# A change to a kernel

A Trainium2 kernel in Tile for eight cores. Each change is traced through the code before it is run; then its result is given, and at the end why.

## The inputs

From the reference program:

~~~python
D_MODEL = 1024
BATCH = 1
SEQ = 256
DEPTH = 2
HEAD_DIM = 64
A_HEADS = 4
A_WIDTH = A_HEADS * HEAD_DIM
B_WIDTH = 256
SHORT_CONV = 3
C_WIDTH = 256
CONF_CONV = 31
D_Q_HEADS = 8
D_KV_HEADS = 2
D_GROUP = D_Q_HEADS // D_KV_HEADS
D_WIDTH = D_Q_HEADS * HEAD_DIM
D_KV_WIDTH = D_KV_HEADS * HEAD_DIM
WINDOW = 128
Q_BLOCK = 128
N_BRANCH = 4
REL_BUCKETS = 32
REL_MAX_DIST = 128
PLE_DIM = 256
D_FF = 2816
EPS = 1e-6
NEG_INF = -1e30
A_QKV_END = 3 * A_WIDTH
A_F_END = A_QKV_END + A_HEADS
B_END = A_F_END + 3 * B_WIDTH
C_END = B_END + 2 * C_WIDTH
D_END = C_END + D_WIDTH + 2 * D_KV_WIDTH
N_IN = D_END + N_BRANCH * D_MODEL
kernel_name = 'hybrid_gated_parallel_mixer'
_drawn_inputs = setup_float32
def setup_float32(seed: int = 0) -> dict:
    key = jax.random.key(0)
    ks = iter(jax.random.split(key, 48))
    def nrm(shape, scale):
        return scale * jax.random.normal(next(ks), shape, jnp.float32)
    def gain(shape):
        return 1.0 + nrm(shape, 0.05)
    D, F = D_MODEL, D_FF
    return {
        'x': nrm((BATCH, SEQ, D), 1.0),
        'p': nrm((DEPTH, BATCH, SEQ, PLE_DIM), 1.0),
        'ffn1_norm_pre': gain((DEPTH, D)),
        'ffn1_w_gu': nrm((DEPTH, D, 2 * F), D ** -0.5),
        'ffn1_w_down': nrm((DEPTH, F, D), F ** -0.5),
        'ffn1_norm_post': gain((DEPTH, D)),
        'mix_norm_pre': gain((DEPTH, D)),
        'w_in': nrm((DEPTH, D, N_IN), D ** -0.5),
        'b_forget': 3.0 + nrm((DEPTH, A_HEADS), 1.0),
        'b_gate': nrm((DEPTH, N_BRANCH * D), 0.1),
        'conv_short': nrm((DEPTH, SHORT_CONV, B_WIDTH), SHORT_CONV ** -0.5),
        'conv_dw': nrm((DEPTH, CONF_CONV, C_WIDTH), CONF_CONV ** -0.5),
        'conv_dw_bias': nrm((DEPTH, C_WIDTH), 0.02),
        'conv_ln_gain': gain((DEPTH, C_WIDTH)),
        'conv_ln_bias': nrm((DEPTH, C_WIDTH), 0.02),
        'attn_sinks': nrm((DEPTH, D_Q_HEADS), 0.5),
        'rel_bias': nrm((REL_BUCKETS, D_Q_HEADS), 0.5),
        'w_br_a': nrm((DEPTH, A_WIDTH, D), A_WIDTH ** -0.5),
        'w_br_b': nrm((DEPTH, B_WIDTH, D), B_WIDTH ** -0.5),
        'w_br_c': nrm((DEPTH, C_WIDTH, D), C_WIDTH ** -0.5),
        'w_br_d': nrm((DEPTH, D_WIDTH, D), D_WIDTH ** -0.5),
        'w_o': nrm((DEPTH, D, D), D ** -0.5),
        'mix_norm_post': gain((DEPTH, D)),
        'ffn2_norm_pre': gain((DEPTH, D)),
        'ffn2_w_gu': nrm((DEPTH, D, 2 * F), D ** -0.5),
        'ffn2_w_down': nrm((DEPTH, F, D), F ** -0.5),
        'ffn2_norm_post': gain((DEPTH, D)),
        'ple_norm_gate': gain((DEPTH, D)),
        'w_ple_gate': nrm((DEPTH, D, D), D ** -0.5),
        'w_ple': nrm((DEPTH, PLE_DIM, D), PLE_DIM ** -0.5),
        'ple_norm_post': gain((DEPTH, D)),
    }
def setup_float32(seed=0):
    import zlib
    import numpy as np
    out = dict(_drawn_inputs(seed))
    spreads = {}
    factors = {'conv_dw_bias': 2.863, 'conv_ln_bias': 6.015, 'attn_sinks': 8.0, 'ple_norm_gate': 6.13}
    for name, (base, spread) in spreads.items():
        noise = np.random.default_rng([zlib.crc32(name.encode()), seed]).standard_normal(out[name].shape)
        drawn = base * np.exp(spread * noise) if base else spread * noise
        out[name] = __import__('jax').numpy.asarray(drawn.astype(out[name].dtype))
    for name, factor in factors.items():
        out[name] = (out[name] * factor).astype(out[name].dtype)
    return out
def setup_inputs():
    return {k: jnp.asarray(v).astype(jnp.bfloat16) for k, v in setup_float32(0).items()}
~~~

## The kernel

This version passes the check below. Parts that the changes do not touch are left out, as marked.

~~~python
import math
import numpy as np
import ml_dtypes
import concourse.bass as bass
from concourse import mybir
BF = mybir.dt.bfloat16
F32 = mybir.dt.float32
I32 = mybir.dt.int32
ALU = mybir.AluOpType
AF = mybir.ActivationFunctionType
AX = mybir.AxisListType
ALL = ("core_a", "core_b", "hbm")
D = 1024
FL = 352
A_F = 768
B0 = 772
C0 = B0 + 768
D0 = C0 + 512
G0 = D0 + 768
# ... lines 20 to 27 stand in the diff
        "ffn2_w_down": (None, ALL, None),
        "w_o": (None, ALL, None),
        "w_br_a": (None, None, ALL),
# ... lines 31 to 39 left out
def _consts():
    ident = np.eye(128, dtype=np.float32)
    j = np.arange(128)[:, None]
    kk = np.arange(256)[None, :]
# ... lines 44 to 65 left out
    return np.concatenate([ident, tri, mask, dm, oh, cj, sel], axis=1).astype(ml_dtypes.bfloat16)
def kernel(tc, ins, outs):
    nc = tc.nc
    V, S, P, T, SP = nc.vector, nc.scalar, nc.gpsimd, nc.tensor, nc.sync
    GROUPS = [list(range(8))]
    out = outs[0]
    from contextlib import ExitStack
    ctx = ExitStack()
    cst = ctx.enter_context(tc.tile_pool(name="cst", bufs=1))
    wp = ctx.enter_context(tc.tile_pool(name="wp", bufs=1))
# ... lines 76 to 82 stand in the diff
    pid = SP.partition_id()
    S.preload_act_table_set("natural_log_exp_and_others")
    xs = cst.tile([32, 1024], BF, name="xs")
    for h in range(2):
        SP.dma_start(out=xs[16 * h:16 * h + 16, :], in_=ins["x"][0, bass.ds(pid * 16 + 128 * h, 16), :])
    tab = nc.inline_tensor(_consts(), name="ktab")
    cid = cst.tile([128, 128], BF, name="cid")
    S.dma_start(out=cid[:], in_=tab[:, 0:128])
    grow0 = cst.tile([16, 128], BF, name="grow0")
    S.dma_start(out=grow0[:], in_=ins["ffn1_norm_pre"].rearrange("l (c p) -> (l c) p", p=128))
    ident = cid[:]
    cn = cst.tile([128, 1184], BF, name="cn")
    P.dma_start(out=cn[:, 128:1184], in_=tab[:, 128:1184])
    tri, cmask = cn[:, 128:384], cn[:, 384:512]
    dmask = cn[:, 512:544]
# ... lines 98 to 103 stand in the diff
        for v in out.shape:
            n *= v
        cost = n * x / 330e3
        acc = 0.0
        if len(bulk) >= 6:
            for prev, c in reversed(bulk):
                acc += c
                if acc >= WINDOW:
                    tc.add_manual_dep(d.ins, prev.ins.name,
                                      mybir.DependencyInfo(mybir.DependencyClass.Sync, mybir.DependencyReason.DATA),
# ... lines 114 to 119 stand in the diff
        for o, c in ((0, 0), (352, 2816)):
# ... lines 121 to 132 stand in the diff
        def lw(dst, n, off):
            ld(t[:, :, dst:dst + n], src[:, :, bass.ds(off, n)], 2.2)
        lw(T3, 32, pid * 32 + C0)
        lw(T3 + 32, 32, pid * 32 + (C0 + 256))
        lw(T3 + 64, 32, pid * 32 + (B0 + 256))
        lw(T3 + 96, 32, pid * 32 + (B0 + 512))
        lw(QK1, 64, pid * 64 + D0)
# ... lines 140 to 154 stand in the diff
        ld(t[:, 4:6, :], ins["w_br_a"][L].rearrange("(q b) n -> q b n", b=2))
        ld(t[:, 6:8, :], ins["w_br_b"][L].rearrange("(q b) n -> q b n", b=2))
        ld(t[:, 8:10, :], ins["w_br_c"][L].rearrange("(q b) n -> q b n", b=2))
        wbr[L] = t
# ... lines 159 to 176 stand in the diff
        def __init__(self, banks):
            self.free = [0.0, 0.0, 0.0]
            self.tasks, self.ev, self.seq = [], {}, 0
            self.banks = [0.0] * banks
        def add(self, gen, t, prio, parent=None):
            task = dict(gen=gen, t=t, prio=prio, req=None, parent=parent, kids=0, seq=self.seq, val=None)
            self.seq += 1
            self.tasks.append(task)
            self.step(task)
        def step(self, task):
            while True:
                try:
                    req = task["gen"].send(task["val"])
                except StopIteration:
                    self.tasks.remove(task)
                    p = task["parent"]
                    if p is not None:
                        p["kids"] -= 1
                        p["t"] = max(p["t"], task["t"])
                        if p["kids"] == 0:
                            p["req"] = ("go",)
                    return
                task["val"] = None
# ... lines 200 to 205 stand in the diff
                    task["req"] = ("join",)
                    task["kids"] = len(req[1])
                    for g in req[1]:
                        pr = task["prio"]
                        if isinstance(g, tuple):
                            g, pr = g[0], pr + g[1]
                        self.add(g, task["t"], pr, task)
                    return
                elif k == "give":
                    self.banks.append(task["t"])
                else:
                    task["req"] = req
                    return
        def start(self, task):
            r = task["req"]
            if r[0] == "join":
                return None
            if r[0] == "go":
                return task["t"]
            if r[0] == "wait":
                return max(task["t"], self.ev[r[1]]) if r[1] in self.ev else None
            if r[0] == "bank":
                return max(task["t"], min(self.banks)) if self.banks else None
            return max(task["t"], self.free[r[0]])
        def run(self):
            while self.tasks:
                best = None
                for task in self.tasks:
                    s0 = self.start(task)
                    if s0 is None:
                        continue
                    key = (s0, task["prio"], task["t"], task["seq"])
                    if best is None or key < best[0]:
                        best = (key, task)
                assert best is not None, [(k["req"], k["seq"]) for k in self.tasks]
                (s0, _, _, _), task = best
                r = task["req"]
                task["t"] = s0
                if r[0] == "bank":
                    self.banks.remove(min(self.banks))
                    task["val"] = pb.tile([128, 512], F32, name="bank")
                elif r[0] not in ("go", "wait"):
                    self.free[r[0]] = s0 + r[1]
                    task["t"] = s0 + r[1] + HOP
                self.step(task)
    def mm(n, cols=128):
        return (PE_, n * (cols / 1950.0 + 0.002))
    def act(n=128, ps=0):
        return (ACT_, 0.10 + n / 1200.0 + 0.02 * ps)
    def dve(n=128):
        return (DVE_, 0.07 + n / 960.0)
    BANK, GIVE = ("bank",), ("give",)
    EX = (2.6, 1.5)
    ones = cst.tile([128, 128], BF, name="ones")
    V.memset(ones[:], 1.0)
    onesD = cst.tile([128, 128], BF, name="onesD")
    V.memset(onesD[:], 1.0 / 256)
    nJ = cst.tile([128, 128], BF, name="nJ")
    V.memset(nJ[:], -1.0 / 256)
    epsb = cst.tile([128, 1], F32, name="epsb")
# ... lines 266 to 276 stand in the diff
        V.memset(t[:], 0.0)
        x4s.append(t)
        t = cst.tile([96, 264], BF, name=f"x3{L}")
        V.memset(t[:], 0.0)
        x3s.append(t)
        for h in range(2):
            t = cst.tile([128, 2, 128], BF, name=f"vp{L}{h}")
            V.memset(t[:], 0.0)
            vps[L, h] = t
    def gain(i, L):
        if i == 0:
            return g0[:, 8 * L:8 * L + 8].unsqueeze(2).broadcast_to([128, 8, 16])
        return gt[:, i, L, :].unsqueeze(2).broadcast_to([128, 8, 16])
    def bc(r, n=16):
        return r[:].unsqueeze(1).broadcast_to([128, 8, n])
    def ag(h, dst, src, pattern="R p f -> S p R f", sizes=None):
        with tc.collective(replica_groups=GROUPS, shared_outs=[dst], sems=1, stream=f"h{h}") as cc:
            (recv,) = cc.sems
            inc = cc.remote_dma_broadcast_einops(dst, src, remote_sem=recv, repeat=pattern, sizes=sizes)
            cc.wait_inc(recv, inc, acquire=[dst])
    def a2a(h, dst, src):
        with tc.collective(replica_groups=GROUPS, shared_outs=[dst], sems=1, stream=f"h{h}") as cc:
            (recv,) = cc.sems
            inc = cc.remote_dma_broadcast_einops(dst, src, remote_sem=recv, rearrange="R p S f -> S p R f")
            cc.wait_inc(recv, inc, acquire=[dst])
    hs = [None, None]
    def rstd(s, sq, o, n=16):
# ... lines 304 to 313 left out
    def pre_norm(h, gi, L, s, o, dst):
        hv = hs[h]
        sq = ap2.tile([128, 8, 16], BF, name=f"sq{h}")
        hg = ap2.tile([128, 8, 16], F32, name=f"hg{h}")
        yield act()
        S.activation(sq[:], hv[:], AF.Square)
        yield dve()
        V.tensor_tensor(hg[:], hv[:], gain(gi, L), ALU.mult)
        r = yield from rstd(s, sq, o)
        yield dve()
        first[h] = V.tensor_tensor(dst, hg[:], bc(r), ALU.mult)
    def gather_u(h, gi, L, s, o):
        u = ap2.tile([128, 8, 16], BF, name=f"u{h}")
        yield from pre_norm(h, gi, L, s, o, u[:])
        U = ap2.tile([128, 8, 8, 16], BF, name=f"U{h}", tag=f"U{h}")
        ag(h, U[:].rearrange("p r c t -> p r (c t)"), u[:].rearrange("p c t -> p (c t)"))
        yield ("set", ("U", h))
        yield ("lat", EX[L])
        return U
    def reduce_post(h, sA, gi, L, f):
        rv = ap2.tile([128, 8, 128], BF, name=f"rv{h}", tag=f"rv{h}")
        a2a(h, rv[:], sA[:].rearrange("p s c t -> p s (c t)"))
        yield ("lat", EX[L])
        yield mm(8)
        for r in range(8):
            T.matmul(f[:, 0:128], lhsT=ident, rhs=rv[:, r, :], start=(r == 0), stop=(r == 7))
        fv = f[:, 0:128].rearrange("p (c t) -> p c t", c=8)
        sq = ap2.tile([128, 8, 16], BF, name=f"sq{h}")
        yield act(128, 1)
        S.activation(sq[:], fv, AF.Square)
        fg = ap2.tile([128, 8, 16], F32, name=f"hg{h}")
        yield dve()
        V.tensor_tensor(fg[:], fv, gain(gi, L), ALU.mult)
        r = yield from rstd(f, sq, 128)
        t = ap2.tile([128, 8, 16], F32, name=f"pt{h}")
        yield dve()
        V.tensor_tensor(t[:], fg[:], bc(r), ALU.mult)
        hn = hp.tile([128, 8, 16], F32, name=f"h{h}")
        yield dve()
# ... lines 353 to 410 stand in the diff
            S.activation(e[0:n, :], e[0:n, :], AF.Ln, bias=1.0)
            yield act(w)
# ... lines 413 to 430 stand in the diff
    lng = cst.tile([128, 2, 2, 2], BF, name="lng")
    r4 = cst.tile([1, 4], BF, name="r4")
    rel = cst.tile([33, 1], BF, name="rel")
    V.memset(rel[32:33, :], 1.0)
    ps_ = cst.tile([32, 2, 256], BF, name="ps_")
    def small_loads_sp():
        for L in range(2):
            SP.dma_start(out=srow[4 * L:4 * L + 4, :],
                         in_=ins["b_gate"][L, :].rearrange("(b n) -> b n", b=4)[:, bass.ds(pid * 128, 128)])
        SP.dma_start(out=r4[:, 2:4], in_=ins["b_forget"].rearrange("l h -> h l")[bass.ds(pid // 2, 1), :])
        for L in range(2):
# ... lines 442 to 446 left out
    for L in range(2):
# ... lines 448 to 455 left out
    for L in range(2):
# ... lines 457 to 461 left out
    def small_loads(a, b, after=None):
# ... lines 463 to 468 left out
    st = cst.tile([128, 32], F32, name="st")
    cdw, csh, bm = [], [], []
    lnn = cst.tile([128, 2, 2, 2], F32, name="lnn")
    lnp = cst.tile([128, 2, 2, 2], F32, name="lnp")
    sc4 = cst.tile([128, 4], F32, name="sc4")
    pT = cst.tile([128, 2, 2, 32], BF, name="pT")
# ... lines 475 to 487 left out
    def prep_mix():
# ... lines 489 to 509 left out
        S.dma_start(out=scr[:].rearrange("(q i) -> q i", i=384), in_=tz[:])
        base = cst.tile([128, 256], BF, name="bmb")
        S.dma_start(out=base[:], in_=scr[127:127 + 128 * 383].rearrange("(q i) -> q i", i=383)[:, 0:256])
        for L in range(2):
# ... lines 514 to 528 left out
        for L in range(2):
# ... lines 530 to 534 left out
            bm.append(t)
        yield ("set", "prep")
    def prep_p():
        b = yield BANK
        yield mm(4, 32)
        for L in range(2):
            for k in range(2):
                o = 32 * (2 * L + k)
                T.matmul(b[:, o:o + 32], lhsT=ps_[:, L, 128 * k:128 * k + 128], rhs=cid[0:32, 0:32], start=True, stop=True)
        yield dve()
# ... lines 545 to 550 stand in the diff
            for k in range(2):
                T.matmul(b[:, 32 * m:32 * m + 32], lhsT=wpl[L][:, k, 128 * m:128 * m + 128], rhs=pT[:, L, k, :],
                         start=(k == 0), stop=(k == 1))
        bv = b[:, 0:256].rearrange("p (c t) -> p c t", c=8)
        sq = ap2.tile([128, 8, 32], BF, name="sqp")
        yield act(256)
        S.activation(sq[:], bv, AF.Square)
        pg = ap2.tile([128, 8, 32], F32, name="pgp")
        yield dve(256)
        V.tensor_tensor(pg[:], bv, gt[:, 7, L, :].unsqueeze(2).broadcast_to([128, 8, 32]), ALU.mult)
        r = yield from rstd(b, sq, 256, 32)
        t = cst.tile([128, 8, 32], F32, name=f"pn{L}")
        yield dve(256)
        V.tensor_tensor(t[:], pg[:], bc(r, 32), ALU.mult)
        yield GIVE
# ... lines 566 to 571 stand in the diff
        K = (h, L)
        nk = 128 * (h + 1)
        tb = yield BANK
        qb = yield BANK
        vb = yield BANK
        uc = ap2.tile([128, 8, 128], BF, name=f"uc{h}", tag=f"rv{h}")
# ... lines 578 to 581 left out
        kTs[h], lhs_[h] = kT, lh
        gth = ap2.tile([128, 4, 128], BF, name=f"gth{h}")
# ... lines 584 to 606 stand in the diff
            yield dve(512)
# ... lines 608 to 626 stand in the diff
                S.activation(e[:, 256 * q:256 * q + 256], e[:, 256 * q:256 * q + 256], AF.Ln, bias=1.0)
            for q in range(2):
                yield act(256)
                S.activation(gth[:].rearrange("p g t -> p (g t)")[:, 256 * q:256 * q + 256],
                             e[:, 256 * q:256 * q + 256], AF.Exp, scale=-1.0)
        def br_c():
            yield ("wait", ("T3", K))
            yield ("wait", "prepc")
            if h == 1:
                yield ("wait", ("glu", (0, L)))
# ... lines 637 to 650 left out
            cb = yield BANK
# ... lines 652 to 661 left out
            for s in range(2):
                T.matmul(cb[:, 128 * s:128 * s + 128], lhsT=cJ,
                         rhs=Yc[:, s, :], start=True, stop=False)
                T.matmul(cb[:, 128 * s:128 * s + 128], lhsT=nJ[:], rhs=Yc[:, 1 - s, :], start=False, stop=True)
            sqc = ap2.tile([128, 2, 128], BF, name=f"sqc{h}")
            yield act(256, 1)
            S.activation(sqc[:].rearrange("p s t -> p (s t)"), cb[:, 0:256], AF.Square)
            yield mm(2)
            for s in range(2):
                T.matmul(cb[:, 256:384], lhsT=onesD[:], rhs=sqc[:, s, :], start=(s == 0), stop=(s == 1))
            rb = ap2.tile([128, 128], F32, name=f"rb{h}")
            yield act(128, 1)
# ... lines 674 to 698 stand in the diff
            if h == 1:
                yield ("wait", ("xb", (0, L)))
            cgs = ap2.tile([32, 128], F32, name=f"cgs{h}")
            yield act(128, 1)
            S.copy(cgs[:], tb[64:96, 0:128])
            c = 128 * h + 2
            yield dve()
            V.tensor_tensor(x3[0:32, c:c + 128], cgs[:], tb[96:128, 0:128], ALU.mult)
            for j in range(1, 3):
                yield dve(64)
# ... lines 709 to 717 stand in the diff
            T.matmul(yps[0:32, 128:256], lhsT=csh[L][:], rhs=x3[:, 128 * h:128 * h + 128], start=True, stop=True)
            ybt = ap2.tile([32, 128], BF, name=f"ybt{h}")
            yield dve()
            V.tensor_tensor(ybt[:], yps[0:32, 128:256], bgs[:], ALU.mult)
            yield mm(1)
            T.matmul(yps[:, 0:128], lhsT=selB, rhs=ybt[:], start=True, stop=False)
            yield ("set", ("B", K))
        def qk():
            yield ("wait", ("K", K))
            yield act(128, 1)
            S.activation(qT[:], qb[:, 0:128], AF.Copy, scale=0.125)
            yield act(128, 1)
            S.copy(kT[:], qb[:, 128:256])
# ... lines 731 to 740 stand in the diff
            e = sm.tile([128, 1], F32, name="lf_e")
            yield act(8)
            S.activation(e[:], zm[:], AF.Exp)
            y = sm.tile([128, 1], F32, name="lf_y")
            yield act(8)
            S.activation(y[:], e[:], AF.Ln, bias=1.0)
            nlf = sm.tile([128, 1], F32, name="lf_n")
            yield dve(8)
            V.scalar_tensor_tensor(nlf[:], nz[:], 0.0, y[:], ALU.max, ALU.add)
            yield dve()
            V.tensor_scalar(lh[:, 0, :], ones[:], nlf[:], None, ALU.mult)
            yield dve()
            V.scalar_tensor_tensor(lh[:, 1, :], ones[:], nlf[:], lh[:, 0, :], ALU.mult, ALU.subtract)
# ... lines 754 to 764 stand in the diff
            yield ("wait", "prep" if br == "d" else ("lh", K))
            s = yield BANK
            x = 0 if br == "d" else 1
            if br == "d":
                n = nk + 1
                yield mm(3 * (h + 1))
                T.matmul(s[:, 0:n], lhsT=ident, rhs=bm[L][:, 256 - nk:257], start=True, stop=False)
            else:
                n = nk
# ... lines 774 to 785 left out
            pr = ap2.tile([128, 257], BF, name=f"pr{br}{h}")
# ... lines 787 to 806 left out
            yield ("wait", ("vp", K))
            yield ("wait", ("B", K) if br == "d" else ("D", K))
# ... lines 809 to 822 left out
        def free_qv():
            yield ("wait", ("xb", K))
            yield ("wait", ("glu", K))
            yield GIVE
            for k in ("vp", "lh", "B"):
                yield ("wait", (k, K))
            yield GIVE
        m4 = ap2.tile([128, 4, 128], BF, name=f"m4{h}")
        m1 = ap2.tile([128, 128], BF, name=f"m1{h}")
        bbs = {}
# ... lines 833 to 853 stand in the diff
        yield ("fork", [(pe(), 0), (ucopy(), 0), (br_c(), -1), (qk(), 0), (vv(), 0), (vcopy(), 0), (br_b(), 0), (attn(), 0),
                        (gates2(), 5), (free_qv(), 0), (fin(), 0)])
        bb = bbs["c"]
        yield mm(2)
# ... lines 858 to 882 stand in the diff
        S.activation(tg[:], pe[:], AF.Exp, scale=-1.0)
        yield mm(2)
        for e in range(2):
            T.matmul(b[:, 256 + 128 * e:384 + 128 * e], lhsT=tg[:, 128 * e:128 * e + 128], rhs=ident, start=True, stop=True)
        t = ap2.tile([128, 8, 16], F32, name=f"pt{h}")
        tv = b[:, 256:512].rearrange("p (e j t) -> p e j t", e=2, j=4)
        yield ("wait", f"pn{L}")
        for e in range(2):
            yield dve(64)
            V.tensor_tensor(t[:].rearrange("p (j e) t -> p e j t", e=2)[:, e], tv[:, e, :, 0:16],
                            pn[L][:, :, 16 * h:16 * h + 16].rearrange("p (j e) t -> p e j t", e=2)[:, e], ALU.mult)
        yield GIVE
        hn = hp.tile([128, 8, 16], F32, name=f"h{h}")
        yield dve()
        V.tensor_tensor(hn[:], hs[h][:], t[:], ALU.add)
        hs[h] = hn
    ident = cid[:]
# ... lines 900 to 917 stand in the diff
        ob = [None, None]
        ob[0] = yield BANK
        ob[1] = yield BANK
        yield mm(8)
        for c in range(8):
            T.matmul(ob[c // 4][0:16, 128 * (c % 4):128 * (c % 4) + 128], lhsT=hb[:, c, :], rhs=ident, start=True, stop=True)
        ot = ap2.tile([16, 1024], BF, name=f"ot{h}", tag=f"sA{h}")
        yield act(512)
        S.copy(ot[:, 0:512], ob[0][0:16, :])
# ... lines 927 to 929 left out
        yield GIVE
        O = ap2.tile([128, 1024], BF, name=f"O{h}", tag=f"U{h}")
        ag(h, O[:], ot[:], "R t f -> S (R t) f")
        SP.dma_start(out=out[0, 128 * h:128 * h + 128, :], in_=O[:])
    def prep():
        yield ("wait", ("U", 1))
        small_loads(NPRE, len(small), first[1])
        yield ("lat", 7.0)
        yield from prep_gains()
# ... lines 939 to 947 stand in the diff
        load_gu(2, 0)
        load_dn(2, 0)
# ... lines 950 to 960 left out
    load_dn(1, 0)
    small_loads_sp()
# ... lines 963 to 970 stand in the diff
        T.matmul(xp[:, 32 * c:32 * c + 32], lhsT=xs[:, 128 * c:128 * c + 128], rhs=cid[0:32, 0:32], start=True, stop=True)
    for h in range(2):
        t = hp.tile([128, 8, 16], F32, name=f"h{h}")
        V.tensor_copy(t[:], xp[:, 0:256].rearrange("p (c x) -> p c x", c=8)[:, :, 16 * h:16 * h + 16])
        hs[h] = t
    small_loads(0, NPRE)
# ... lines 977 to 984 stand in the diff
    ctx.close()
~~~

## The check

Each version is built for the chip and then run in the instruction-level simulator with its race detector on. The run must end, and the outputs must be finite and agree with the reference within bounds. A version can fail by a data race, a semaphore race, a deadlock, NaN or inf, wrong values, a read of memory that it has not written, or a refusal by the build. The simulator fills memory that was never written with NaN and refuses most reads of bytes that still belong to an earlier tile. Tile gives a tile its slot at its first write; tiles of one tag take their slots in the order in which the code first writes them, while other ready work may be reordered; a deadlock over slots is found when the kernel is built.

## Change 1, to the kernel above

~~~diff
--- before.py
+++ after.py
@@ -20,8 +20,9 @@
 EPS = 1e-6
 NEG = -1e30
 WINDOW = 2.6
-QK1, QK2, T3, T4, GT, VF = 0, 128, 256, 384, 416, 928
-WIN_N = 928 + 97
+SHARE = 0.72
+QK1, QK2, T3, TV, GT, F1 = 0, 128, 256, 384, 512, 1024
+WIN_N = 1025
 def input_shard_spec():
     return {
         "ffn1_w_down": (None, ALL, None),
@@ -76,7 +77,8 @@
     ap2 = ctx.enter_context(tc.tile_pool(name="act", bufs=1))
     hp = ctx.enter_context(tc.tile_pool(name="hp", bufs=2))
     sm = ctx.enter_context(tc.tile_pool(name="sm", bufs=4))
-    pb = ctx.enter_context(tc.tile_pool(name="pb", bufs=8, space=bass.MemoryType.PSUM))
+    pb = ctx.enter_context(tc.tile_pool(name="pb", bufs=6, space=bass.MemoryType.PSUM))
+    pr_ = ctx.enter_context(tc.tile_pool(name="pr", bufs=1, space=bass.MemoryType.PSUM))
     dr = ctx.enter_context(tc.tile_pool(name="dr", bufs=1, space=bass.MemoryType.DRAM))
     blk = tc.block(name="net", schedule_with_timeline_sim=True)
     blk.__enter__()
@@ -98,6 +100,7 @@
     cJ, selB = cn[:, 928:1056], cn[0:32, 1056:1184]
     wgu, wdn, win, wbr, wo, wpg, wpl = {}, {}, {}, {}, {}, {}, {}
     bulk = []
+    clock, arrive = [3.2], {}
     def ld(out, in_, x=1.0):
         d = SP.dma_start(out=out, in_=in_)
         n = 2
@@ -114,6 +117,7 @@
                                       reason="pace the weight stream")
                     break
         bulk.append((d, cost))
+        clock[0] += cost / SHARE
     def load_gu(f, L):
         t = wp.tile([128, 8, 704], BF, name=f"wgu{f}{L}", tag="wgu", bufs=3)
         src = ins[f"ffn{f}_w_gu"][L].rearrange("(k p) n -> p k n", p=128)
@@ -121,12 +125,14 @@
             for q in range(2):
                 ld(t[:, 4 * q:4 * q + 4, o:o + 352], src[:, 4 * q:4 * q + 4, bass.ds(pid * FL + c, FL)])
         wgu[f, L] = t
+        arrive["gu", f, L] = clock[0]
     def load_dn(f, L):
         t = wp.tile([128, 3, 1024], BF, name=f"wdn{f}{L}", tag="wdn", bufs=3)
         src = ins[f"ffn{f}_w_down"][L]
         ld(t[:, 0:2, :], src[0:256, :].rearrange("(k p) n -> p k n", p=128))
         ld(t[0:96, 2, :], src[256:352, :])
         wdn[f, L] = t
+        arrive["dn", f, L] = clock[0]
     def load_win(L):
         t = wp.tile([128, 8, WIN_N], BF, name=f"win{L}", tag="win")
         src = ins["w_in"][L].rearrange("(k p) n -> p k n", p=128)
@@ -140,15 +146,16 @@
         lw(QK1 + 64, 64, (pid // 2) * 64)
         lw(QK2, 64, (pid // 4) * 64 + (D0 + 512))
         lw(QK2 + 64, 64, (pid // 2) * 64 + 256)
-        lw(VF, 64, (pid // 4) * 64 + (D0 + 640))
-        lw(VF + 64, 32, pid * 32 + 512)
-        lw(VF + 96, 1, (pid // 2) + A_F)
-        lw(T4, 32, pid * 32 + B0)
+        lw(F1, 1, (pid // 2) + A_F)
+        lw(TV + 32, 64, (pid // 4) * 64 + (D0 + 640))
+        lw(TV + 96, 32, pid * 32 + 512)
+        lw(TV, 32, pid * 32 + B0)
         for b in range(4):
             for q in range(2):
                 ld(t[:, 4 * q:4 * q + 4, GT + 128 * b:GT + 128 * b + 128],
                    src[:, 4 * q:4 * q + 4, bass.ds(pid * 128 + (G0 + 1024 * b), 128)], 2.0)
         win[L] = t
+        arrive["win", L] = clock[0]
     def load_mix(L):
         t = wp.tile([128, 10, 128], BF, name=f"wbr{L}")
         ld(t[:, 0:4, :], ins["w_br_d"][L].rearrange("(q b) n -> q b n", b=4))
@@ -159,18 +166,21 @@
         t = wp.tile([128, 1024], BF, name=f"wo{L}")
         ld(t[:], ins["w_o"][L])
         wo[L] = t
+        arrive["wo", L] = clock[0]
     def load_pg(L):
         t = wp.tile([128, 8, 1024], BF, name=f"wpg{L}")
         src = ins["w_ple_gate"][L].rearrange("(k p) n -> p k n", p=128)
         for q in range(8):
             ld(t[:, q:q + 1, :], src[:, q:q + 1, :])
         wpg[L] = t
+        arrive["pg", L] = clock[0]
     def load_pl(L):
         t = wp.tile([128, 2, 1024], BF, name=f"wpl{L}")
         src = ins["w_ple"][L].rearrange("(k p) n -> p k n", p=128)
         for q in range(2):
             ld(t[:, q:q + 1, :], src[:, q:q + 1, :])
         wpl[L] = t
+        arrive["pl", L] = clock[0]
     PE_, ACT_, DVE_ = 0, 1, 2
     HOP = 0.15
     class Order:
@@ -200,6 +210,8 @@
                 k = req[0]
                 if k == "set":
                     self.ev[req[1]] = task["t"]
+                elif k == "prio":
+                    task["prio"] += req[1]
                 elif k == "lat":
                     task["t"] += req[1]
                 elif k == "fork":
@@ -266,11 +278,14 @@
     V.memset(epsb[:], EPS)
     gt = cst.tile([128, 8, 2, 8], F32, name="gt")
     g0 = cst.tile([128, 16], F32, name="g0")
-    upad = []
+    upad, sqpad = [], []
     for h in range(2):
         t = cst.tile([128, 8, 32], BF, name=f"upad{h}")
         V.memset(t[:], 0.0)
         upad.append(t)
+        t = cst.tile([128, 8, 32], BF, name=f"sqpad{h}")
+        V.memset(t[:], 0.0)
+        sqpad.append(t)
     x4s, x3s, vps = [], [], {}
     for L in range(2):
         t = cst.tile([128, 288], BF, name=f"x4{L}")
@@ -353,58 +368,77 @@
         V.tensor_tensor(hn[:], hs[h][:], t[:], ALU.add)
         hs[h] = hn
     def norm_gather(h, sA, g1, g2, L):
-        f = yield BANK
-        yield from reduce_post(h, sA, g1, L, f)
-        U = yield from gather_u(h, g2, L, f, 160)
-        yield GIVE
+        yield ("prio", -3)
+        yield from reduce_post(h, sA, g1, L, fb[h])
+        U = yield from gather_u(h, g2, L, fb[h], 160)
+        yield ("prio", 3)
         return U
-    def out_proj(h, lhs, rhs, nk):
+    def out_proj(h, lhs, rhs, nk, last=None, res=None):
         sA = ap2.tile([128, 8, 8, 16], BF, name=f"sA{h}", tag=f"sA{h}")
+        if res is not None:
+            res.append(sA)
+        uid[0] += 1
+        u = uid[0]
+        bk = {}
+        def mmul(c0, m, ks):
+            for k in ks:
+                T.matmul(bk[c0][:, 128 * (m - c0):128 * (m - c0) + 128], lhsT=lhs(m, k), rhs=rhs(k),
+                         start=(k == 0), stop=(k == nk - 1))
+        def pe():
+            groups = ((0, 4), (4, 6), (6, 8))
+            early = set()
+            if last is not None:
+                for c0, c1 in groups:
+                    bk[c0] = yield BANK
+                    yield mm(nk - 1)
+                    mmul(c0, c0, range(nk - 1))
+                yield ("wait", last)
+            for c0, c1 in groups:
+                if last is None:
+                    bk[c0] = yield BANK
+                for m in range(c0, c1):
+                    ks = range(nk - 1, nk) if last is not None and m == c0 else range(nk)
+                    yield mm(len(ks))
+                    mmul(c0, m, ks)
+                yield ("set", (u, c0))
+        left = {0: 1, 4: 1, 6: 2}
+        def evac(b, c0, c1, eng):
+            yield ("wait", (u, b))
+            src = bk[b][:, 128 * (c0 - b):128 * (c1 - b)].rearrange("p (c s t) -> p s c t", c=c1 - c0, s=8)
+            yield act(128 * (c1 - c0)) if eng is S else dve(128 * (c1 - c0))
+            (S.copy if eng is S else V.tensor_copy)(sA[:, :, c0:c1, :], src)
+            left[b] -= 1
+            if left[b] == 0:
+                yield GIVE
+        yield ("fork", [pe(), evac(0, 0, 4, S), evac(4, 4, 6, V), evac(6, 6, 7, V), evac(6, 7, 8, S)])
+        return sA
+    uid = [0]
+    def ffn(h, U, f, L):
+        wg, wd = wgu[f, L], wdn[f, L]
+        hid = ap2.tile([128, 3, 128], BF, name=f"hid{h}")
         uid[0] += 1
         u = uid[0]
         bk = {}
         def pe():
-            for c0, c1 in ((0, 4), (4, 6), (6, 8)):
-                bk[c0] = yield BANK
-                yield mm(nk * (c1 - c0))
-                for m in range(c0, c1):
-                    for k in range(nk):
-                        T.matmul(bk[c0][:, 128 * (m - c0):128 * (m - c0) + 128], lhsT=lhs(m, k), rhs=rhs(k),
-                                 start=(k == 0), stop=(k == nk - 1))
-                yield ("set", (u, c0))
-        def evac(c0, c1, eng):
-            yield ("wait", (u, c0))
-            src = bk[c0][:, 0:128 * (c1 - c0)].rearrange("p (c s t) -> p s c t", c=c1 - c0, s=8)
-            yield act(128 * (c1 - c0)) if eng is S else dve(128 * (c1 - c0))
-            (S.copy if eng is S else V.tensor_copy)(sA[:, :, c0:c1, :], src)
-            yield GIVE
-        yield ("fork", [pe(), evac(0, 4, S), evac(4, 6, V), evac(6, 8, S)])
-        return sA
-    uid = [0]
-    def ffn(h, U, f, L):
-        wg, wd = wgu[f, L], wdn[f, L]
-        gb0 = yield BANK
-        gb1 = yield BANK
-        ub = yield BANK
-        hid = ap2.tile([128, 3, 128], BF, name=f"hid{h}")
-        uid[0] += 1
-        u = uid[0]
-        def pe():
-            for b, o, ms in ((gb0, 0, (0, 1)), (gb1, 0, (2,)), (ub, 352, (0, 1, 2))):
+            yield ("wait", ("gu", f, L))
+            for o, ms in ((0, (0, 1)), (0, (2,)), (352, (0, 1)), (352, (2,))):
+                b = yield BANK
+                bk[o, ms[0]] = b
                 for m in ms:
                     n = 128 if m < 2 else 96
                     c = 128 * (m - ms[0])
-                    yield mm(8)
                     for k in range(8):
+                        if k % 4 == 0:
+                            yield mm(4)
                         T.matmul(b[0:n, c:c + 128], lhsT=wg[:, k, o + 128 * m:o + 128 * m + n],
                                  rhs=U[:, :, k, :], start=(k == 0), stop=(k == 7))
                 yield ("set", (u, o, ms[0]))
-        def el(gb, m, w):
+        def el(m, w):
             n = 128 if m < 2 else 96
             e = ap2.tile([128, w], F32, name=f"fe{h}{m}")
             t = ap2.tile([128, w], F32, name=f"ft{h}{m}")
-            g = gb[0:n, 0:w]
             yield ("wait", (u, 0, m))
+            g = bk[0, m][0:n, 0:w]
             yield act(w, 1)
             S.activation(e[0:n, :], g, AF.Exp, scale=-1.0)
             yield act(w)
@@ -413,18 +447,22 @@
             S.activation(e[0:n, :], e[0:n, :], AF.Exp, scale=-1.0)
             yield dve(w)
             V.tensor_tensor(t[0:n, :], e[0:n, :], g, ALU.mult)
-            yield ("wait", (u, 352, 0))
+            yield GIVE
+            yield ("wait", (u, 352, m))
             yield dve(w)
             V.tensor_tensor(hid[0:n, :, :].rearrange("p m t -> p (m t)")[:, 128 * m:128 * m + w], t[0:n, :],
-                            ub[0:n, 128 * m:128 * m + w], ALU.mult)
-        yield ("fork", [pe(), el(gb0, 0, 256), el(gb1, 2, 128)])
-        yield GIVE
-        yield GIVE
-        yield GIVE
+                            bk[352, m][0:n, 0:w], ALU.mult)
+            yield GIVE
+            yield ("set", (u, "hid", m))
         kk = (128, 128, 96)
-        sA = yield from out_proj(h, lambda m, k: wd[0:kk[k], k, 128 * m:128 * m + 128],
-                                 lambda k: hid[0:kk[k], k, :], 3)
-        return sA
+        def down():
+            yield ("wait", (u, "hid", 0))
+            yield ("wait", ("dn", f, L))
+            return (yield from out_proj(h, lambda m, k: wd[0:kk[k], k, 128 * m:128 * m + 128],
+                                        lambda k: hid[0:kk[k], k, :], 3, (u, "hid", 2), res))
+        res = []
+        yield ("fork", [pe(), el(0, 256), el(2, 128), down()])
+        return res[0]
     grow = cst.tile([128, 128], BF, name="grow")
     srow = cst.tile([32, 128], BF, name="srow")
     V.memset(srow[:], 0.0)
@@ -545,6 +583,7 @@
         V.tensor_copy(pT[:].rearrange("p l k t -> p (l k t)"), b[:, 0:128])
         yield GIVE
     def ple_proj(L):
+        yield ("wait", ("pl", L))
         b = yield BANK
         yield mm(16, 32)
         for m in range(8):
@@ -566,6 +605,7 @@
         pn[L] = t
         yield ("set", f"pn{L}")
     kTs, lhs_ = {}, {}
+    GO = (0, 1, 3, 2)
     def mixer(h, U, L):
         w = win[L]
         x4, x3 = x4s[L], x3s[L]
@@ -584,23 +624,30 @@
         Yc = ap2.tile([128, 2, 128], BF, name=f"Yc{h}")
         Yd = ap2.tile([128, 8, 128], BF, name=f"Yd{h}")
         yc2 = ap2.tile([128, 2, 128], BF, name=f"yc2{h}")
-        yps_ = {}
+        yps_, fz_ = {}, {}
         def proj(b, o, c0, m):
             for k in range(8):
                 T.matmul(b[0:m, o:o + 128], lhsT=w[:, k, c0:c0 + m], rhs=U[:, :, k, :], start=(k == 0), stop=(k == 7))
         def pe():
-            for nme, b, o, c0, m in (("T3", tb, 0, T3, 128), ("Q", qb, 0, QK1, 128), ("K", qb, 128, QK2, 128)):
-                yield mm(8)
-                proj(b, o, c0, m)
-                yield ("set", (nme, K))
+            yield ("wait", ("win", L))
+            yield mm(8)
+            proj(tb, 0, T3, 128)
+            yield ("set", ("T3", K))
+            yield mm(8)
+            proj(qb, 0, QK1, 128)
             yield ("wait", ("uc", K))
-            yield mm(8, 97)
+            fz = yield BANK
+            fz_[0] = fz
+            yield mm(8, 20)
             for k in range(8):
-                T.matmul(vb[:, 0:97], lhsT=uc[:, k, :], rhs=w[:, k, VF:VF + 97], start=(k == 0), stop=(k == 7))
+                T.matmul(fz[:, 0:1], lhsT=uc[:, k, :], rhs=w[:, k, F1:F1 + 1], start=(k == 0), stop=(k == 7))
+            yield ("set", ("F", K))
             yield mm(8)
-            proj(vb, 128, T4, 32)
+            proj(qb, 128, QK2, 128)
+            yield ("set", ("K", K))
+            yield mm(8)
+            proj(vb, 0, TV, 128)
             yield ("set", ("V", K))
-            yield ("set", ("T4", K))
         def ucopy():
             yield dve(512)
             V.tensor_copy(uc[:, 0:4, :].rearrange("p c (r t) -> p c r t", r=8), U[:, :, 0:4, :].rearrange("p r c t -> p c r t"))
@@ -608,19 +655,19 @@
             V.tensor_copy(uc[:, 4:8, :].rearrange("p c (r t) -> p c r t", r=8), U[:, :, 4:8, :].rearrange("p r c t -> p c r t"))
             yield ("set", ("uc", K))
         def gates():
-            yield ("wait", ("T4", K))
+            yield ("wait", ("V", K))
             gb = yield BANK
             e = ap2.tile([128, 512], F32, name=f"ge{h}")
             for m in range(4):
                 for k in range(8):
                     if k % 2 == 0:
                         yield mm(2)
-                    T.matmul(gb[:, 128 * m:128 * m + 128], lhsT=w[:, k, GT + 128 * m:GT + 128 * m + 128], rhs=U[:, :, k, :],
+                    T.matmul(gb[:, 128 * m:128 * m + 128], lhsT=w[:, k, GT + 128 * GO[m]:GT + 128 * GO[m] + 128], rhs=U[:, :, k, :],
                              start=(k == 0), stop=(k == 7))
             for m in range(4):
                 yield act(128, 1)
                 S.activation(e[:, 128 * m:128 * m + 128], gb[:, 128 * m:128 * m + 128], AF.Exp,
-                             bias=st[:, 4 * L + m:4 * L + m + 1], scale=-1.0)
+                             bias=st[:, 4 * L + GO[m]:4 * L + GO[m] + 1], scale=-1.0)
             yield GIVE
             for q in range(2):
                 yield act(256)
@@ -674,25 +721,21 @@
             S.activation(rb[:], cb[:, 256:384], AF.Ln, bias=epsb[:])
             yield act()
             S.activation(rb[:], rb[:], AF.Exp, scale=-0.5)
-            xc = ap2.tile([128, 2, 128], F32, name=f"xc{h}")
-            yield dve(256)
-            V.tensor_tensor(xc[:], cb[:, 0:256].rearrange("p (s t) -> p s t", s=2),
-                            rb[:].unsqueeze(1).broadcast_to([128, 2, 128]), ALU.mult)
             bbs["c"] = cb
-            ec = ap2.tile([128, 256], F32, name=f"ec{h}")
-            zc = ap2.tile([128, 2, 128], F32, name=f"zc{h}")
-            for s in range(2):
+            def half(i):
+                xc = ap2.tile([128, 128], F32, name=f"xc{h}{i}")
+                yield dve()
+                V.scalar_tensor_tensor(xc[:], cb[:, 128 * i:128 * i + 128], lnp[:, 0, L, i:i + 1], rb[:], ALU.mult, ALU.mult)
+                ec = ap2.tile([128, 128], F32, name=f"ec{h}{i}")
+                yield act(150)
+                S.activation(ec[:], xc[:], AF.Exp, scale=-1.0, bias=lnn[:, 1, L, i:i + 1])
                 yield act()
-                S.activation(ec[:, 128 * s:128 * s + 128], xc[:, s, :], AF.Exp,
-                             scale=lnn[:, 0, L, s:s + 1], bias=lnn[:, 1, L, s:s + 1])
+                S.activation(ec[:], ec[:], AF.Ln, bias=1.0)
+                yield act()
+                S.activation(ec[:], ec[:], AF.Exp, scale=-1.0)
                 yield dve()
-                V.tensor_scalar(zc[:, s, :], xc[:, s, :], lnp[:, 0, L, s:s + 1], lnp[:, 1, L, s:s + 1], ALU.mult, ALU.add)
-            yield act(256)
-            S.activation(ec[:], ec[:], AF.Ln, bias=1.0)
-            yield act(256)
-            S.activation(ec[:], ec[:], AF.Exp, scale=-1.0)
-            yield dve(256)
-            V.tensor_tensor(yc2[:].rearrange("p s t -> p (s t)"), ec[:], zc[:].rearrange("p s t -> p (s t)"), ALU.mult)
+                V.scalar_tensor_tensor(yc2[:, i, :], xc[:], lnp[:, 1, L, i:i + 1], ec[:], ALU.add, ALU.mult)
+            yield ("fork", [half(0), half(1)])
         def br_b():
             yield ("wait", ("T3", K))
             yield ("wait", "prepc")
@@ -709,9 +752,9 @@
                 V.tensor_copy(x3[32 * j:32 * j + 32, c - j:c - j + 128], x3[0:32, c:c + 128])
             yield ("set", ("xb", K))
             bgs = ap2.tile([32, 128], F32, name=f"bgs{h}")
-            yield ("wait", ("T4", K))
+            yield ("wait", ("V", K))
             yield act(128, 1)
-            S.copy(bgs[:], vb[0:32, 128:256])
+            S.copy(bgs[:], vb[0:32, 0:128])
             yps = yield BANK
             yps_[0] = yps
             yield mm(1)
@@ -731,10 +774,11 @@
             yield GIVE
             yield ("set", ("qk", K))
         def vv():
-            yield ("wait", ("V", K))
+            yield ("wait", ("F", K))
             nz = sm.tile([128, 1], F32, name="lf_z")
             yield dve(8)
-            V.tensor_scalar(nz[:], vb[:, 96:97], sc4[:, 2 + L:3 + L], -1.0, ALU.add, ALU.mult)
+            V.tensor_scalar(nz[:], fz_[0][:, 0:1], sc4[:, 2 + L:3 + L], -1.0, ALU.add, ALU.mult)
+            yield GIVE
             zm = sm.tile([128, 1], F32, name="lf_m")
             yield dve(8)
             V.scalar_tensor_tensor(zm[:], nz[:], -1.0, nz[:], ALU.mult, ALU.min)
@@ -754,11 +798,16 @@
             yield ("set", ("lh", K))
         def vcopy():
             yield ("wait", ("V", K))
+            vf = ap2.tile([128, 128], BF, name=f"vf{h}")
+            yield dve()
+            V.tensor_copy(vf[:], vb[:, 0:128])
+            yield mm(1)
+            T.matmul(vb[:, 128:256], lhsT=vf[:], rhs=ident, start=True, stop=True)
             v8 = vp[:].rearrange("k x (p e) -> k x p e", e=8)
             yield dve(64)
-            V.tensor_copy(v8[:, 0, :, 0:4], vb[:, 0:64].rearrange("k (p b) -> k p b", b=4))
+            V.tensor_copy(v8[:, 0, :, 0:4], vb[:, 160:224].rearrange("k (p b) -> k p b", b=4))
             yield dve(32)
-            V.tensor_copy(v8[:, 1, :, 4:6], vb[:, 64:96].rearrange("k (p b) -> k p b", b=2))
+            V.tensor_copy(v8[:, 1, :, 4:6], vb[:, 224:256].rearrange("k (p b) -> k p b", b=2))
             yield ("set", ("vp", K))
         def head(br):
             yield ("wait", ("qk", K))
@@ -833,21 +882,20 @@
         wb = wbr[L]
         def fin():
             yield ("wait", ("Yd", K))
+            yield ("wait", ("wo", L))
             bb = yield BANK
-            for g, lst in ((0, (4, 5)), (1, (6, 7)), (3, (0, 1, 2, 3))):
+            for o, lst in ((0, (4, 5)), (128, (6, 7)), (256, (0, 1, 2, 3))):
                 yield mm(len(lst))
                 for i, b in enumerate(lst):
-                    T.matmul(bb[:, 128 * g:128 * g + 128], lhsT=wb[:, b, :], rhs=Yd[:, b, :], start=(i == 0), stop=(i == len(lst) - 1))
+                    T.matmul(bb[:, o:o + 128], lhsT=wb[:, b, :], rhs=Yd[:, b, :], start=(i == 0), stop=(i == len(lst) - 1))
             yield ("wait", ("gth", K))
-            yield dve(256)
-            V.tensor_tensor(m4[:, 0:2, :], gth[:, 0:2, :], bb[:, 0:256].rearrange("p (g t) -> p g t", g=2), ALU.mult)
-            yield dve()
-            V.tensor_tensor(m4[:, 3, :], gth[:, 3, :], bb[:, 384:512], ALU.mult)
+            yield dve(384)
+            V.tensor_tensor(m4[:, 0:3, :], gth[:, 0:3, :], bb[:, 0:384].rearrange("p (g t) -> p g t", g=3), ALU.mult)
             yield GIVE
             yield dve(64)
             V.tensor_tensor(m4[:, 0, :], m4[:, 0, :], m4[:, 1, :], ALU.add)
             yield dve(64)
-            V.tensor_tensor(m4[:, 0, :], m4[:, 0, :], m4[:, 3, :], ALU.add)
+            V.tensor_tensor(m4[:, 0, :], m4[:, 0, :], m4[:, 2, :], ALU.add)
         def gates2():
             yield from gates()
             yield ("set", ("gth", K))
@@ -858,25 +906,47 @@
         for i in range(2):
             T.matmul(bb[:, 384:512], lhsT=wb[:, 8 + i, :], rhs=yc2[:, i, :], start=(i == 0), stop=(i == 1))
         yield dve()
-        V.tensor_tensor(m4[:, 2, :], gth[:, 2, :], bb[:, 384:512], ALU.mult)
+        V.tensor_tensor(m4[:, 3, :], gth[:, 3, :], bb[:, 384:512], ALU.mult)
         yield GIVE
         yield dve(64)
-        V.tensor_tensor(m1[:], m4[:, 0, :], m4[:, 2, :], ALU.add)
+        V.tensor_tensor(m1[:], m4[:, 0, :], m4[:, 3, :], ALU.add)
         sA = yield from out_proj(h, lambda m, k: wo[L][:, 128 * m:128 * m + 128], lambda k: m1[:], 1)
         return sA
     def ple(h, L, f):
-        up = upad[h]
-        yield from pre_norm(h, 6, L, f, 160, up[:, :, 0:16])
+        up, sq = upad[h], sqpad[h]
+        hv = hs[h]
+        negr = sm.tile([128, 1], F32, name="ple_n")
         b = yield BANK
-        yield mm(8, 256)
-        for j in range(4):
-            for k in range(8):
-                T.matmul(b[32 * j:32 * j + 32, 0:256], lhsT=up[:, k, :], rhs=wpg[L][:, k, 256 * j:256 * j + 256],
-                         start=(k == 0), stop=(k == 7), tile_position=(0, 32 * j))
+        def stats():
+            yield act()
+            S.activation(sq[:, :, 0:16], hv[:], AF.Square)
+            yield mm(32, 8)
+            for j in range(4):
+                for c in range(8):
+                    T.matmul(f[32 * j:32 * j + 32, 200:201], lhsT=sq[:, c, :], rhs=ones[:, 0:1], start=(c == 0), stop=(c == 7),
+                             tile_position=(0, 32 * j))
+            l = sm.tile([128, 1], F32, name="ple_l")
+            yield act(8)
+            S.activation(l[:], f[:, 200:201], AF.Ln, scale=1.0 / D, bias=epsb[:])
+            r = sm.tile([128, 1], F32, name="ple_r")
+            yield act(8)
+            S.activation(r[:], l[:], AF.Exp, scale=-0.5)
+            yield dve(8)
+            V.tensor_scalar(negr[:], r[:], -1.0, None, ALU.mult)
+        def gate():
+            yield dve()
+            V.tensor_tensor(up[:, :, 0:16], hv[:], gain(6, L), ALU.mult)
+            yield ("wait", ("pg", L))
+            yield mm(8, 256)
+            for j in range(4):
+                for k in range(8):
+                    T.matmul(b[32 * j:32 * j + 32, 0:256], lhsT=up[:, k, :], rhs=wpg[L][:, k, 256 * j:256 * j + 256],
+                             start=(k == 0), stop=(k == 7), tile_position=(0, 32 * j))
+        yield ("fork", [gate(), stats()])
         tg = ap2.tile([128, 256], BF, name=f"tg{h}")
         pe = ap2.tile([128, 256], F32, name=f"pe{h}")
         yield act(256, 1)
-        S.activation(pe[:], b[:, 0:256], AF.Exp, scale=-1.0)
+        S.activation(pe[:], b[:, 0:256], AF.Exp, scale=negr[:])
         yield act(256)
         S.activation(pe[:], pe[:], AF.Ln, bias=1.0)
         yield act(256)
@@ -900,18 +970,18 @@
     first = {}
     def stream(h):
         for L in range(2):
-            f = yield BANK
-            U = yield from gather_u(h, 0, L, f, 0)
-            yield GIVE
+            yield ("prio", -3)
+            U = yield from gather_u(h, 0, L, fb[h], 0)
+            yield ("prio", 3)
             sA = yield from ffn(h, U, 1, L)
             U = yield from norm_gather(h, sA, 1, 2, L)
             sA = yield from mixer(h, U, L)
             U = yield from norm_gather(h, sA, 3, 4, L)
             sA = yield from ffn(h, U, 2, L)
-            f = yield BANK
-            yield from reduce_post(h, sA, 5, L, f)
-            yield from ple(h, L, f)
-            yield GIVE
+            yield ("prio", -3)
+            yield from reduce_post(h, sA, 5, L, fb[h])
+            yield from ple(h, L, fb[h])
+            yield ("prio", 3)
         hb = ap2.tile([128, 8, 16], BF, name=f"hb{h}")
         yield dve()
         V.tensor_copy(hb[:], hs[h][:])
@@ -939,9 +1009,6 @@
         yield ("lat", 2.0)
         yield from prep_mix()
         yield from prep_p()
-    def at(t, gen):
-        yield ("lat", t)
-        yield from gen
     def loads():
         load_win(0)
         load_mix(0)
@@ -963,8 +1030,10 @@
     loads()
     ms = tc.manual_schedule(engines={mybir.EngineType.PE, mybir.EngineType.Activation, mybir.EngineType.DVE})
     ms.__enter__()
-    order = Order(8)
-    xp = pb.tile([128, 512], F32, name="bank")
+    order = Order(6)
+    order.ev.update(arrive)
+    fb = [pr_.tile([128, 512], F32, name=f"fb{h}") for h in range(2)]
+    xp = fb[0]
     T.matmul(xp[:, 256:272], lhsT=grow0[:], rhs=cid[0:16, 0:16], start=True, stop=True)
     V.tensor_copy(g0[:], xp[:, 256:272])
     for c in range(8):
@@ -977,8 +1046,8 @@
     order.add(stream(0), 4.0, 0)
     order.add(stream(1), 4.1, 1)
     order.add(prep(), 0.0, 2)
-    order.add(at(40.0, ple_proj(0)), 0.0, 3)
-    order.add(at(80.0, ple_proj(1)), 0.0, 3)
+    order.add(ple_proj(0), 0.0, 4)
+    order.add(ple_proj(1), 0.0, 4)
     order.run()
     ms.__exit__(None, None, None)
     blk.__exit__(None, None, None)
~~~

### Trace

1. Diff inventory.
- Constants: `T4`/`VF` become `TV=384`, `GT=512`, `F1=1024`, `WIN_N=1025`; `SHARE` is new.
- Pools: `pb` has 6 banks, `pr_` is new with bufs=1.
- Loads: `clock` and `arrive` are filled by each loader; `lw` targets move.
- `Order`: new request `"prio"`. New `sqpad` tiles.
- `norm_gather`, `stream`: use the fixed `fb[h]`.
- `out_proj`: early K-tiles, evacuation split in four. `ffn`: four banks, `down()` inside the fork.
- `ple_proj`: waits on arrival.
- Mixer: V is projected feature-major then transposed; F has bank `fz`; gate order `GO`; layer norm is split in `half(i)`; `fin` uses 384 columns.
- `ple`: statistics beside the gate matmul, `scale=negr[:]`.
- `Order(6)`, `xp = fb[0]`, `at` removed.

2. Weight columns. `TV` holds B at 384:416, the d value at 416:480, the a value at 480:512. Gates fill 512:1024, F is column 1024. `WIN_N` = 1025 covers all of it, with no overlap and no unwritten column.

3. PSUM total. `pb` takes 6 banks; `fb0` and `fb1` have different names, hence one bank each in `pr_`. 6 + 2 = 8, all that a partition has.

4. Do the columns of `fb[h]` collide? `reduce_post` uses 0:128, with statistics from 128; `gather_u` starts at 160 with n=16 in `norm_gather` and at 0 in `stream`; ple uses 200:201. Setup uses 0:256 and 256:272 of `fb[0]` before the streams. Groups that each begin with a `first_mm` on one bank and quadrant must not be open together, since the Trainium skill's PSUM page says a `first_mm` clears a whole bank per written quadrant. The identity sum over r = 0..7 ends before its Square reads it, and rstd follows that. The four ple groups write quadrants 0..3, each closed at c=7 before the next. No partial sum is cut.

5. Early accumulation in `out_proj`, nk=3. For bank 0: k=0,1 of m=0, then after hid 2, `range(2, 3)` for m=0 with stop, then m=1 with k=0,1,2. Banks 4 and 6 do the same with m=4 and m=6. Each bank has only its first m open until that m closes. The early part reads hid chunks 0 and 1, written before `(u, "hid", 0)` is set, which `down` waits for. Chunk 2 covers 96 rows and is read as `hid[0:96]`.

6. Evacuation. Bank 6 is read as columns 0:128 by V and 128:256 by S, `left[6]` = 2, with one GIVE on the second. ACT and DVE on one bank would be a collision if unordered, but the two reads are of one tensor, which Tile serializes by bank. All eight m slices of `sA` are written.

7. FFN banks. Each `el` gives its gate bank after the multiply that reads g, and its up bank after the second multiply. That is four takes and four gives. `bk[352, m]` is looked up after the wait on `(u, 352, m)`. `res` is assigned before the fork runs, and `out_proj` appends `sA` at once, so `res[0]` exists.

8. Can `down` starve its own `pe` of a bank? `down` begins only after hid 0, which follows `(352, 0)` by a semaphore hop and a DVE multiply. The `pe` task asks for its fourth bank straight after `(352, 0)`, before `down` asks for any, and `el` has returned two gate banks by about then. With two streams the danger needs an unusual alignment of times; the simulated clock separates the requests.

9. Mixer banks. Both streams can hold tb, qb, vb while waiting for `win`, all 6. `fz` is then needed before K. The tb bank comes back after xb and glu, neither of which needs K or `fz`. The waiting `fz` has an earlier task time, but the key compares start times and then prio, so `cb` at prio -1 could win a tie. `cb` is requested after the glu work; the `fz` request follows T3 and Q. At tb's return stream 0's `cb` can win that bank; once `fz` has one, it is given back after one DVE op, and qk then gives qb. Stream 1's `glu` waits only on stream 0's. Progress exists; exact instants depend on left-out lines.

10. `prepc` must not depend on banks held by both mixers. prep starts 7.0 after U of stream 1, while mixers follow a whole FFN and two exchanges. The exact bank use of `prep_mix` is left out.

11. Transposed V. `vf` is [feature, token], and `matmul(lhsT=vf, rhs=ident)` yields [token, feature] at 128:256. Features 32:96 land at 160:224 and 96:128 at 224:256, matching the two copies. `bgs` reads `vb[0:32, 0:128]`, the B features. Another engine's access to the same bank is ordered by the tensor dependency. vb is given after vp, lh and B, so every reader precedes the GIVE. F is read from `fz_[0][:, 0:1]` after `("F", K)`.

12. Gates. `GO=(0,1,3,2)` is applied to weight and bias alike. Slot 2 is branch d, matched by bb 256:384; slot 3 is branch c, used with `m4[:, 3, :]`. `fin` sums slots 0, 1, 2 and `m1` adds 3: all four branches.

13. `half(i)`: xc = cb·gain·rb, exp(-xc + lnn bias), then (xc + bias)·sigmoid. This equals the old scale/bias form. One PSUM tensor input, one SBUF: legal. `bbs["c"]` is set before the fork.

14. ple. `up` is now hv·gain without r, and the sigmoid input is rescaled by per-partition `negr`. Row 32j+t of `b` matches row 32j+t of f column 200, because sq's column t is the output row. Padding columns 16:32 were set to zero, so Ln sees eps, finite. The fork joins before `negr` is read. A [P,1] scale is allowed by ScalarE.

15. Does `ple_proj(0)` read `pT` before `prep_p` writes it? Only the clock separates them. Charges: start 3.2, gu 6.1, dn 3.0, win about 18.6, mix and wo 2.5, second gu and dn 9.1, pl 2.2. The sum is near 45 even with pg after it, later than the former 40. prep began in the teens. The write is emitted first. Layer 1 comes far later.

16. SBUF growth: `sqpad` 1 KiB and `vf` 0.5 KiB, offset by a smaller LN scratch. Arrival keys match the wait tuples.

17. Ranking: no certain fault follows. The riskiest new access is the pT read in `ple_proj`, closed by the arrival time near 45; next is six-bank contention, eased by tb's return without `fz`. The forecast is a pass, with residual risk of a bank deadlock in `Order`.

Verdict before the run: it passes the check (chance of passing: 77 in 100).

### Result

The version read memory that it had not written, or went out of bounds.

~~~text
concourse.bass_interp.WorkerFailure: Worker process crashed during simulation: 1 (exit code 1), 2 (exit code 1), 3 (exit code 1), 4 (exit code 1), 5 (exit code 1), 6 (exit code 1), 7 (exit code 1), 8 (exit code 1)
Worker 1 raised RuntimeError: Attempt to read data for sbuf tensor pT_176 (id: 38) accessed memory that's uninitialized
(The other workers' errors are in this exception's `raised`, and on stderr.)
~~~

## Trying a fix

The message reports a read of SBUF tensor `pT_176` (id 38) before any write. The only printed reader of `pT` is `ple_proj`; its writer is the `tensor_copy` in `prep_p`. Change 1 replaced `at(40.0, ...)` and `at(80.0, ...)` by `yield ("wait", ("pl", L))`. That event is put in `order.ev` from `arrive` before the run and stands for `wpl[L]` only. `prep_p` comes after all of `prep_mix`, whose full length is left out. So `Order` can emit the reader first, and Tile adds no dependency on a later write. Step 15 saw this pair and trusted estimated times. A repair can supply an event set after the copy and awaited before the bank. `reduce_post` reads `gt` with no event either; its writer is likely `prep_gains`, so it gets one too.

~~~diff
--- before.py
+++ after.py
@@ -357,4 +357,5 @@
         yield act(128, 1)
         S.activation(sq[:], fv, AF.Square)
+        yield ("wait", "gains")
         fg = ap2.tile([128, 8, 16], F32, name=f"hg{h}")
         yield dve()
@@ -582,6 +583,8 @@
         yield dve()
         V.tensor_copy(pT[:].rearrange("p l k t -> p (l k t)"), b[:, 0:128])
+        yield ("set", "pT")
         yield GIVE
     def ple_proj(L):
+        yield ("wait", "pT")
         yield ("wait", ("pl", L))
         b = yield BANK
@@ -1007,4 +1010,5 @@
         yield ("lat", 7.0)
         yield from prep_gains()
+        yield ("set", "gains")
         yield ("lat", 2.0)
         yield from prep_mix()
~~~

Both calls of `ple_proj` now follow the copy into `pT` in emission order, so Tile sees a read after a write. `ple_proj` waits before it takes a bank, and `prep` needs only `("U", 1)`, set before either new wait is reached by stream 1, so no cycle of events appears. No tile or bank is added. What remains is contention for six banks with a later `pn`, and a fault that the first one hid. Chance of passing: 82 in 100.

The patched version passed the check.

The run confirms that the version with both events passes; it was not run on a chip. The `"pT"` pair cures the fault and gives up only an emission of `ple_proj` before the copy. The `"gains"` pair was not tested alone and rests on a guess at left-out lines. The forecast's "`prep` needs only `("U", 1)`" is false: `prep_p` also has `b = yield BANK`. Setting `"pT"` at the end of `prep_p` would serve too.

## Why change 1 failed

Tile makes a read depend only on writes that stand earlier in the emitted order, and `Order.run` emits in simulated-time order, as its `key` of start time and `prio` shows. A clock estimate therefore gives a chance order, while a `set` and a `wait` force one. Before the change, `at(40.0, ...)`, the old timings and 8 banks kept the reader late enough.

What delayed the writer is likely only: two mixers can hold all 6 banks while they wait for `("win", L)`, and `prep` at priority 2 loses ties to the streams. The exact instants, and which L, rest on left-out lines.

By the code, a chip would be harmed too (not run): the matmuls would multiply whatever SBUF held, and `pn[L]` is multiplied into the result added to `hs[h]`.

The trace in hindsight. Step 15 asked the right question and closed it wrongly. Its arithmetic holds: 3.2 + 6.1 + 3.0 + 18.6 + 2.5 + 9.1 + 2.2 gives 44.7. That sum dates only the arrival of `wpl`. For the writer it says "prep began in the teens. The write is emitted first", which takes the start of `prep` for its end. After that start come `prep_gains`, a further `("lat", 2.0)`, `prep_mix` and the bank request of `prep_p`, and none of these was timed.

Being later than 40 was no proof either, since 40 was shown to be safe only under the old timings and 8 banks. The printed code of the two tasks showed no event between them, so no arrival estimate could close the question.

Step 9 had noted that both mixers can hold all 6 banks, and step 10 considered only `prepc`, not the delay to `prep_p`. Step 17 then called the `pT` read "closed by the arrival time near 45", which names the right access with a reason that does not order it.

To carry over. When a change replaces a fixed start time with an event in a scheduler that decides emission order, check for every buffer the task reads that its write is emitted before the scheduler runs, or earlier in the task's own chain, or is followed by an event that the task waits for, directly or through other events; an estimated time for another buffer does not order the write of this one.
